# A change to a kernel

A Trainium2 kernel in raw Bass. Each change is traced through the code before it is run; then its result is given, and at the end why.

## The inputs

From the reference program:

~~~python
D_MODEL = 1024
BATCH = 1
SEQ = 256
DEPTH = 2
GRID_W = 64
CTX_LEN = 256
HEAD_DIM = 64
N_SLOTS = D_MODEL // HEAD_DIM
CONV_CH = D_MODEL // 2
CONV_W = 3
NA_HEADS = N_SLOTS // 2
NA_ROWS = 8
NA_COLS = 16
SWA_HEADS = N_SLOTS // 2
SWA_KV_HEADS = max(1, SWA_HEADS // 4)
SWA_WINDOW = 128
BLOCK = 128
DIFF_HEADS = N_SLOTS // 4
D_FF = 256 * math.ceil(8 * D_MODEL / 3 / 256)
N_EXPERTS = 8
TOP_K = 2
D_FF_EXPERT = D_FF // 2
ROPE_THETA = 10000.0
EPS = 1e-6
NEG = -1e30
N_EVEN = (DEPTH + 1) // 2
N_ODD = DEPTH // 2
NA_W = NA_HEADS * HEAD_DIM
EV_Q = 3 * CONV_CH + NA_W
EV_KV = 2 * NA_W
EV_OUT = CONV_CH + NA_W
C_Q = SWA_HEADS * HEAD_DIM
C_KV = SWA_KV_HEADS * HEAD_DIM
D_QK = DIFF_HEADS * 2 * HEAD_DIM
D_V = DIFF_HEADS * 2 * HEAD_DIM
OD_Q = C_Q + D_QK
OD_KV = 2 * C_KV + D_QK + D_V
OD_OUT = C_Q + D_V
DEPTH_2 = 1
A_HEAD_DIM = 64
A_HEADS_PER_GROUP = 4
A_GROUPS = ((128, 1), (512, 4), (2048, 16))
A_HEADS = A_HEADS_PER_GROUP * len(A_GROUPS)
B_HEADS = 8
B_NOPE = 64
def setup_inputs(seed=0):
    out = dict(first_inputs(seed))
    for name, value in second_inputs(seed + 1).items():
        if name != "x":
            out[name + "_2"] = value
    return out
def setup_inputs(seed=0):
    import zlib
    import numpy as np
    out = dict(_drawn_inputs(seed))
    spreads = {}
    factors = {'ev_q_g': 8.0,
     'ev_k_g': 8.0,
     'ev_rpb': 8.0,
     'od_cq_g': 8.0,
     'od_ck_g': 8.0,
     'od_sink': 8.0,
     'od_dq_g': 8.0,
     'od_dk_g': 5.448,
     'od_lam_q1': 3.032,
     'od_lam_k2': 5.406,
     'b_gate_2': 8.0,
     'mla_q_norm_2': 3.251,
     'od_subln_g': 3.112}
    for name, (base, spread) in spreads.items():
        noise = np.random.default_rng([zlib.crc32(name.encode()), seed]).standard_normal(out[name].shape)
        drawn = base * np.exp(spread * noise) if base else spread * noise
        out[name] = jnp.asarray(drawn.astype(out[name].dtype))
    for name, factor in factors.items():
        out[name] = (out[name] * factor).astype(out[name].dtype)
    return out
~~~

## The kernel

This version passes the check below. Parts that the changes do not touch are left out, as marked.

~~~python
import itertools
import math
from collections import Counter
from contextlib import ExitStack
import numpy as np
import concourse.bass as bass
from concourse import mybir
F32 = mybir.dt.float32
R32 = mybir.dt.float32r
U32 = mybir.dt.uint32
I32 = mybir.dt.int32
ALU = mybir.AluOpType
ACT = mybir.ActivationFunctionType
AX = mybir.AxisListType
D = 1024
# ... lines 16 to 18 left out
KT = D // 128
(IDN, SEL, ROPC, ROPS, RAC, RAS, RMC, RMS, COLM, IOT, REV, NCORE) = (
    0, 128, 384, 448, 512, 528, 544, 576, 608, 672, 680, 808)
IOTS, UPPER, ONES, NMOE = 0, 128, 256, 384
SWAM, DILM, NCONST = NCORE + NMOE, NCORE + NMOE + 512, NCORE + NMOE + 2048
CAP = 128
SHAPES = {
# ... lines 26 to 41 left out
WEIGHTS = ("ada_w", "ev_w_in", "ev_w_out", "ffn_w1", "ffn_w3", "ffn_w2", "od_w_in", "od_w_out", "moe_w1", "moe_w3",
# ... lines 43 to 73 left out
    col = np.arange(64)
# ... lines 75 to 94 left out
    def then_inc(self, sem, n):
        return self
class Count:
# ... lines 98 to 101 left out
    wait_ge = sem_inc = value_load = nothing
# ... lines 103 to 106 left out
JOINT = {
# ... lines 108 to 114 left out
    "mod_v": ("grow", "spr", "stq_lo", "msum", "gsum", "gcp"), "mod_a": ("silu", "stq_hi", "cb"),
    "ff_v": ("fth", "fhl", "rt", "tsq", "thl"), "ff_a": ("fsil", "fhh", "trl", "thh"),
    "lam_v": ("tab", "lam_s", "lam_u"), "route_v": ("mdf", "sel", "mcnt"),
    "moe_v": ("hot", "gxt_v", "xgl", "hmul", "htl", "acc", "ypl"), "moe_a": ("pt", "gxt_a", "xgh", "hsil", "hth", "yph"),
# ... lines 119 to 125 stand in the diff
SEM_OF = {name: sem for sem, names in JOINT.items() for name in names}
class Book:
    def __init__(self):
        self.at, self.now, self.sems, self.counting, self.by = {}, Counter(), {}, True, {}
    def did(self, name, *key, by=1):
        sem = SEM_OF.get(name, name)
        self.now[sem] += by
        if self.counting:
            assert (name, *key) not in self.at, (name, key)
            assert self.by.setdefault(sem, self.engine) == self.engine, (name, sem)
            self.at[name, *key] = sem, self.now[sem]
        assert self.at[name, *key] == (sem, self.now[sem]), (name, key)
        return self.sems.get(sem), by
# ... lines 139 to 141 left out
class Due:
    def __init__(self, book, past=()):
        self.book, self.past = book, dict(past)
    def __call__(self, *events):
# ... lines 146 to 148 left out
        for event in events:
            sem, at = self.book.at[event]
            if self.past.get(sem, 0) < at:
                self.past[sem] = out[sem] = at
# ... lines 153 to 155 left out
class Weight:
    def __init__(self, name, shape, at=None, turned=False):
        self.name, self.at, self.turned = name, [(0, n) for n in shape] if at is None else at, turned
    def __getitem__(self, idx):
        idx = idx if isinstance(idx, tuple) else (idx,)
        spans, out = list(self.at), []
        for span in spans:
# ... lines 163 to 169 left out
            else:
                lo, hi, _ = want.indices(b - a)
# ... lines 172 to 183 left out
        at = [p for p in self.at if not (isinstance(p, tuple) and isinstance(p[0], tuple))]
# ... lines 185 to 206 left out
def sub(x, *idx):
    return tuple(y[idx] for y in x)
# ... lines 209 to 213 left out
def _build(nc, ctx, I, cst_d, scr_d, out_d, packed):
    W = {name: Weight(name, SHAPES[name]) for name in WEIGHTS}
    book = Book()
    did = book.did
    FIRST, LAST = 16512, 229344
    def cols(name, col, n, dt=F32, parts=128):
        assert FIRST + 4 * (col + n) <= LAST, (name, col + n)
        return nc.alloc_sbuf_tensor_at(name, [parts, n], dt, offset=FIRST + 4 * col)[:, :]
# ... lines 222 to 236 left out
    H = E0(4 * D)
    h_t = [H[:, t * D:(t + 1) * D] for t in range(4)]
# ... lines 239 to 241 left out
    GBC, SM = E0(2048), E0(384)
    EXPO = E0(8)
    SLOT0 = E0.col
    WORK = SLOT0 + 3 * 4096
# ... lines 246 to 255 left out
    CB0 = (LAST - FIRST) // 4 - 2048
# ... lines 257 to 284 left out
    LF.col = LF0
# ... lines 286 to 305 left out
    A3.col = A30
    XN, XR, XT, SQ = A3.some(2, 512), A3.some(4, 512), A3.some(2, 512), A3.some(2, 512)
    M = Region("moe", WORK)
# ... lines 309 to 313 left out
    IXu, FLG = M(16, U32), M(8, I32)
    SHR = M(16)
    MACC = M.some(2, 1024)
# ... lines 317 to 319 left out
    M.col = M0
    PM = [v3(M(1024, R32), 8) for _ in range(2)]
    XG = v3(M.pair(1024), KT)
    TMG, SILm, HDm = M.some(2, 512), M.some(2, 512), M.some(2, 512)
    HT = v3(M.pair(1408), 11)
# ... lines 325 to 330 stand in the diff
    QA, KA, VA = v3(S(1536), 6), v3(S(1536), 6), v3(S(1536), 2)
    QCT, KCT = v3(S.pair(1024), 4), v3(S.pair(512), 2)
    KPE = S(64)
    XRs, RTs, SQs = S.some(3, 512), S.some(2, 384), S.some(2, 512)
    slot_s = slot(S.col)
# ... lines 336 to 339 left out
    S.col = S0
# ... lines 341 to 344 left out
    QTMS = [QA.rearrange("p c t -> p (c t)")[:, t * 768:(t + 1) * 768] for t in range(2)]
# ... lines 346 to 348 left out
    S.col = S0 + 6144
# ... lines 350 to 352 left out
    S.col = S1
    mixT = v3(S.pair(2048), KT)
    YOs = [GA[t][:, 1024:2048] for t in range(2)]
    JUNK = VA.rearrange("p t f -> p (t f)")[:, 0:512]
    T = Region("mlp", WORK)
    PG2 = T(1024)
# ... lines 359 to 361 left out
    T.col = T0
    HIDt = v3(T.pair(32 * 256), 32)
    RLt, YOt, JK = T.some(4, 512), T.some(2, 1024), T(512)
    slot_t = slot(T.col)
    class Tile:
# ... lines 367 to 371 left out
        def lo(self):
            return v3(slot_lo[self.slot][:, 0:self.k * self.n], self.k)
        def hi(self):
            return v3(slot_hi[self.slot][:, 0:self.k * self.n], self.k)
    TILES = []
    lent = {}
    place, in_use, bank_of, emptied = {}, {}, {}, {}
    def bank(*key):
        return PS[bank_of[key]]
    def empties(key, *events):
        if book.counting:
            emptied.setdefault(key, []).extend(events)
    xs_d = [I["x"][0, 0:128, :], I["x"][0, 128:256, :], I["ctx"][0, 0:128, :], I["ctx"][0, 128:256, :]]
    def col(name, k=0):
        return VT[:, VROW[name] + k:VROW[name] + k + 1]
    SS = SM[:, 40:72]
    SSN = [SM[:, 80 + 8 * i:88 + 8 * i] for i in range(8)]
    NEGM, DEN, RD, WM = SM[:, 144:176], SM[:, 176:208], SM[:, 208:240], SM[:, 240:304]
# ... lines 390 to 393 left out
    def spr(p):
        if p < 2:
            return [("spr", p, hf) for hf in range(2)]
        return [("sprb" if MODS[p][3] else "spr", p)]
# ... lines 398 to 413 left out
    NORM = {
        "a": dict(after="x", free=[],
                  xs=[V[:, 0:1024], V[:, 1024:2048]] + XSa, tm=TMa, out=AT4a, tiles=4, mod=[
            groups("n1a", sc1, sh1, 0), groups("n1a", sc1, sh1, 1)]),
        "f": dict(after=("o", 0), free=[("prod", "o", 0, 1, 3)], xs_free=[("pv", "a0", 31)], xs=XSf, tm=TMf, out=AT4f, tiles=4, mod=[
# ... lines 419 to 427 stand in the diff
        w["out_free"] = w["tm_free"] = w["free"]
        w.setdefault("xs_free", w["free"])
# ... lines 430 to 439 left out
    ODD_UNITS = [(k, t) for k, n in (("cq", 2), ("dq", 2), ("ckv", 4), ("dk", 4)) for t in range(n)]
# ... lines 441 to 454 left out
    def loaded():
        out, held = [], []
        for i, t in enumerate(TILES):
            held.append(i)
            if not t.sums:
                out += held[-1:] + held[:-1]
                held = []
        return out
    def next_tiles(at, *events):
        n = max([place[event] for event in events], default=0)
        busy = max([i for i in range(max(n - 4, 0), n) if not TILES[i].sums], default=0)
        busy = min([busy] + [in_use[event] for event in events if place[event] == n])
        while at["tile"] < len(TILES):
            i, t = at["tile"], TILES[at["tile"]]
            if t.gate != at["gate"] or t.slot not in at["slots"] or i >= n + at["ahead"] or (not t.sums and t.prev is not None and t.prev >= min(n - 1, busy)):
# ... lines 470 to 479 stand in the diff
            body(1)
            at.update(due=outer, gate="")
        with e.Else():
            for name, n in list(book.now.items()):
                if n > before[name]:
                    if before[name]:
                        e.wait_ge(book.sems.get(name), before[name])
                    e.sem_inc(book.sems.get(name), n - before[name])
    def normed(N, p, k):
        return [(f, N, p, k - k % 2) for f in ("nhi", "nlo")]
    def h_done(stage, t):
        if stage == "x":
            return [("d_x",)]
        if stage in ("mix", "mlp"):
            return [("post", stage, t, half) for half in range(2)]
        if stage == "moe":
            return [("moe_h", t)]
        return [("res", stage, half, t) for half in range(2)]
    class Unit:
        def __init__(self, qk, v, group, cols, first, last, n, pre, sink=None, diff=False, skew=False):
# ... lines 500 to 643 left out
    def tensor_program(e):
        due = Due(book)
        state = dict(tile=0, due=due, gate="", sums=iter(()), loads=None, adds=None)
        open_slots, turn_of = [0, 1, 2] + slot_e, Counter()
        last_in, after_slot, holder = {}, {}, {}
        def done(name, *key):
            if book.counting:
                n = place[name, *key] = state["tile"]
                in_use[name, *key] = next((i for i in range(max(n - 8, 0), n) if TILES[i].done is None), n)
            return did(name, *key)
        def use(src, k, n, gate=""):
            i = state["tile"]
            state["tile"] += 1
            if book.counting:
                s = min(state["loads"] or open_slots, key=lambda s: last_in.get(s, s - 100))
                packed.place(src)
                TILES.append(Tile(src, k, n, s, last_in.get(s), gate))
                last_in[s] = i
            t = TILES[i]
            for s, n_ in state["due"](("hi", i), ("lo", i)):
                e.wait_ge(s, n_)
            return t, t.hi(), t.lo()
# ... lines 666 to 683 left out
        def consumed(t, *event):
            t.done = event
            for p, jj in itertools.islice(state["sums"], 1):
                sums(p, jj)
        RINGS = {"8": range(8), "6": range(6), "5": range(5), "4": range(4), "7": (0, 1, 2, 3, 4, 6, 7), "o": (6, 7),
                 "m": (5,), "c": (4, 5), "x": (0, 1, 2, 3), "y": (4, 5, 6, 7)}
        def take(ring, *key):
            r = RINGS[ring]
            b = r[turn_of[ring] % len(r)]
            turn_of[ring] += 1
            if book.counting:
                bank_of[key] = b
            for s, n in state["due"](*emptied.get(holder.get(b), ())):
                e.wait_ge(s, n)
            holder[b] = key
            return PS[b]
        def mm3(out, L, R, start, stop):
            (lh, ll), (rh, rl) = L, R
            e.matmul(out, ll, rh, start=start, stop=False)
            e.matmul(out, lh, rl, start=False, stop=False)
            return e.matmul(out, lh, rh, start=False, stop=stop)
# ... lines 705 to 707 left out
        def proj(key, x, nt, K, src, n, ready, ring="8", stop=True):
            bs = [take(ring, *key, t) for t in range(nt)]
            kc = 2048 // n
            for k0 in range(0, K, kc):
                m = min(kc, K - k0)
                tile, hi, lo = use(src[k0 * 128:(k0 + m) * 128, :], m, n)
                for t in range(nt):
                    for k in range(k0, k0 + m):
                        for s, n_ in state["due"](*ready(t, k)):
                            e.wait_ge(s, n_)
                        p = mm3(bs[t][:, 0:n], x(k, t), sub((hi, lo), slice(None), k - k0), k == 0,
                                stop and k == K - 1)
                    if k0 + m == K and stop:
                        p.then_inc(*done("prod", *key, t))
                if k0 + m < K or not stop:
                    p.then_inc(*done("part", *key, k0))
                    consumed(tile, "part", *key, k0)
                else:
                    consumed(tile, "prod", *key, nt - 1)
            return bs
# ... lines 728 to 742 left out
            consumed(tiles[-1][0], "prod", *key, nt - 1)
# ... lines 744 to 757 left out
            consumed(tile, "prod", *key, (m - 1) // per)
# ... lines 759 to 778 left out
                        consumed(tile, "prod", *key, m - 1)
# ... lines 780 to 794 left out
                                consumed(tile, "prod", "conv", *key)
# ... lines 796 to 930 left out
        x4 = lambda A: (lambda k, t: sub(A, slice(None), k, slice(t * 128, (t + 1) * 128)))
# ... lines 932 to 937 left out
        state.update(sums=iter(SUMS[0:2]), loads=(0, 1), adds=(2,))
# ... lines 939 to 946 left out
        state.update(loads=None, adds=None)
# ... lines 948 to 950 left out
        for half in range(2):
# ... lines 952 to 996 left out
        for half in range(2):
            proj(("o", 1, half), x4(YT), 2, KT, W["od_w_out"][0][:, half * 512:half * 512 + 512], 512,
                 lambda t, k: fin_done("a1", t if k < 4 else 2 + t), "6")
        for k0 in range(0, KT, 2):
# ... lines 1001 to 1043 left out
        def hidden(r, ex, c):
            f0, fw = CH[c]
            bs = {nm: take("8", "h" + nm, r, ex, c) for nm in ("1", "3")}
            for k0 in (0, 4):
                for nm in ("1", "3"):
                    tile, hi, lo = use(W["moe_w" + nm][0, ex, k0 * 128:(k0 + 4) * 128, f0:f0 + fw], 4, fw,
# ... lines 1050 to 1057 left out
        def turn_hidden(r, ex, c):
# ... lines 1059 to 1064 left out
            m.then_inc(*done("hturn", r, ex, c))
        def scatter(r, ex):
            pt = PTm[ex % 2]
            for t in range(2):
                for half in range(2):
                    hs = slice(half * 512, half * 512 + 512)
# ... lines 1071 to 1075 left out
                    m.then_inc(*done("scat", r, ex, t, half))
        def experts(r):
            gather(r, 0)
            for ex in range(8):
# ... lines 1080 to 1086 left out
                yb = [take("8", "y", r, ex, half) for half in range(2)]
                for k0 in range(0, 11, 2):
                    m_ = min(2, 11 - k0)
                    tile, hi, lo = use(W["moe_w2"][0, ex, k0 * 128:(k0 + m_) * 128, :], m_, D, "again" if r else "")
# ... lines 1091 to 1097 left out
                    m.then_inc(*done("y", r, ex, k0))
# ... lines 1099 to 1103 left out
            scatter(r, 7)
        if book.counting:
# ... lines 1106 to 1119 stand in the diff
            if 0 < n < 5:
                for t in range(2):
                    head_turn(("s", n - 1, t), XRs[(2 * (n - 1) + t) % 3], 3, [("srot", n - 1, t)])
        for g, (c0, w_) in enumerate(((2304, 512), (2816, 288))):
            proj(("lat", g), x4(AT2s), 2, KT, w_in[:, c0:c0 + w_], w_, rdy("s"))
# ... lines 1125 to 1137 left out
        for t in range(2):
            for w, src in (("q", QTMS[t]), ("k", KTMS[t])):
                for hb in range(2):
# ... lines 1141 to 1146 left out
                    m.then_inc(*done("mqt", w, t, hb))
        attend("a3")
        for nm, x, k_, st in (("a", OAT, 2, "a2"), ("b", OBT, 4, "a3")):
            for half in range(2):
                proj(("wo" + nm, half), x4(x), 2, k_, W[f"w_o_{nm}_2"][:, half * 512:half * 512 + 512], 512,
                     lambda t, k: fin_done(st, (t, 1) if st == "a2" else t))
        for t in range(2):
# ... lines 1154 to 1161 stand in the diff
        if book.counting:
            open_slots.append(slot_t)
# ... lines 1164 to 1186 stand in the diff
            return at["due"](*events)
        def feed(*events):
            for i, t in next_tiles(at, *events):
                if t.sums:
                    continue
                for s, n in due((f"raw{t.slot}", i)):
                    e.wait_ge(s, n)
                e.activation(t.hi(), t.raw(), ACT.Copy).then_inc(*did("hi", i))
        def norm_square(N, t):
            w = NORM[N]
            for s, n in due(*h_done(w["after"], t), *w["xs_free"]):
                e.wait_ge(s, n)
            e.activation(w["xs"][t], h_t[t], ACT.Square, accum_out=SS[:, t:t + 1]).then_inc(*did("nsq", N, t))
        def norm_scale(N, t):
            for s, n in due(("nrs", N, t)):
                e.wait_ge(s, n)
            e.activation(NORM[N]["xs"][t], h_t[t], ACT.Copy, scale=SS[:, t:t + 1]).then_inc(*did("xn_a", N, t))
# ... lines 1204 to 1209 left out
        def norm_turned(N, p):
            w = NORM[N]
            sc, sh, gains = w["mod"][p]
            for k0 in range(0, KT, 2):
                feed(("nt", N, p, k0))
                c = p * 4 + k0 // 2
                if k0 % 4:
                    for s, n in due(("nt", N, p, k0), *gains, *(tm_free(N, c)), *w["tm_free"]):
                        e.wait_ge(s, n)
                    for k in (k0, k0 + 1):
                        o = slice((k - k0) * 256, (k - k0) * 256 + 256)
                        i_ = bank("nt", N, p, k0)[:, o]
                        if sh is None:
                            m = e.activation(w["tm"][c % 3][:, o], i_, ACT.Copy, scale=sc(k))
                        else:
                            m = e.activation(w["tm"][c % 3][:, o], i_, ACT.Identity, scale=sc(k), bias=sh(k))
                    m.then_inc(*did("ntm_a", N, p, k0))
                    empties(("nt", N, p, k0), ("ntm_a", N, p, k0))
                if k0:
                    norm_hi(N, p, k0 - 2)
            norm_hi(N, p, KT - 2)
        def high(name, key, dst, src, *events):
            for s, n in due(*events):
                e.wait_ge(s, n)
            e.activation(dst, src, ACT.Copy).then_inc(*did(name, *key))
# ... lines 1235 to 1429 left out
        for half in range(2):
            for t in range(2):
                feed(("prod", "o", 1, half, t))
        free = [("prod", "o", 1, 1, 1), ("res", ("o", 1), 1, 1)]
# ... lines 1434 to 1437 left out
        for t in range(2):
            for s, n in due(*h_done(("o", 1), t)):
                e.wait_ge(s, n)
            e.activation(XSm[t], h_t[t], ACT.Square, accum_out=SS[:, t:t + 1]).then_inc(*did("msq", t))
            high("mxh", (t,), XSP[t][0], XSm[t], ("mxn", t))
        for k0 in range(0, KT, 2):
# ... lines 1444 to 1482 left out
        def experts(r):
            gathered(r, 0)
            for ex in range(8):
                silu(r, ex, 0)
# ... lines 1487 to 1492 stand in the diff
                feed(("y", r, ex, 2))
                turned_hi(r, ex, 2)
# ... lines 1495 to 1497 left out
                for half in range(2):
                    high("yph", (r, ex, half), YP[0][:, half * 512:half * 512 + 512], bank("y", r, ex, half),
                         ("y", r, ex, 10), *xg_free(r, ex, "scat", 1, 1))
# ... lines 1501 to 1507 stand in the diff
        e.dma_start(BG[0:1, :], I["b_gate_2"].rearrange("(o n) -> o n", o=1)).then_inc(*did("bg", "row", by=16))
        e.dma_start(PG, I["norm_mix_post_2"].rearrange("(o n) -> o n", o=1).broadcast_to([128, D])).then_inc(
            *did("bg", by=16))
# ... lines 1511 to 1520 stand in the diff
            if t:
                dst = (QA if n_ < 2 else KA)[:, (n_ % 2) * 3:(n_ % 2) * 3 + 3, t * 128:(t + 1) * 128]
                high("sqk_a", (n_, t), dst, v3(bank("ht", "s", n_, t)[:, 0:384], 3), ("ht", "s", n_, t))
# ... lines 1524 to 1549 left out
        for g in range(2):
# ... lines 1551 to 1555 left out
            for t in range(2):
# ... lines 1557 to 1559 left out
                e.activation(SQs[t][:, 0:w_], bank("lat", g, t)[:, 0:w_], ACT.Square,
                             accum_out=SSN[2 * g + t][:, 0:1]).then_inc(*did("lsq", g, t))
# ... lines 1562 to 1602 left out
        for t in range(2):
            for kb in range(2):
# ... lines 1605 to 1630 stand in the diff
            feed(("prod", "mlp1", f0, 0))
            for s, n in due(("prod", "mlp1", f0, 0), *([("tsq", f0 - 4)] if c > 1 else normed_lo("t", 0))):
                e.wait_ge(s, n)
# ... lines 1634 to 1643 stand in the diff
            return at["due"](*events)
        def link():
            at["chain"] += 1
            return did("v", at["chain"])
        def linked():
            return due(("v", at["chain"]))
        def feed(*events):
            n = max([place[event] for event in events], default=0)
            for i, t in next_tiles(at, *events):
                if t.sums:
                    at["owed"].append(i)
                    continue
                while at["owed"] and held_by(at["owed"][0]) <= loaded().index(i):
                    add(9)
                for s, m in due(("hi", i)):
                    e.wait_ge(s, m)
                e.tensor_tensor(t.lo(), t.raw(), t.hi().bitcast(F32), ALU.subtract).then_inc(*did("lo", i))
            while at["sums"] and at["owed"] and at["owed"][0] < n:
                add(at["sums"])
# ... lines 1663 to 1676 left out
        def summed(i, t):
# ... lines 1678 to 1681 left out
            for c in range(2):
                for v in range(nv):
                    k = 2 * jj + c
                    x = GM_OF[p][:, v * 8 + k:v * 8 + k + 1] if gate else MODT_OF[p][:, 2 * k + v:2 * k + v + 1]
                    junk = slot_sum[t.slot][:, (c * nv + v) % 2 * 1024:(c * nv + v) % 2 * 1024 + 1024]
# ... lines 1687 to 1690 left out
                    elif v == nv - 1:
                        m.then_inc(*link())
# ... lines 1693 to 1719 left out
        def means(name, key, x, w_, *events):
            for s, n in due(*events):
                e.wait_ge(s, n)
            e.tensor_scalar(x, x, 1.0 / w_, EPS, ALU.mult, ALU.add).then_inc(*did(name, *key))
        def norm_scale(N, t):
            means("nms", (N, t), SS[:, t:t + 1], D, ("nsq", N, t))
            if t % 2 == 0:
                for s, n in due(("nrs", N, t), ("nsq", N, t)):
                    e.wait_ge(s, n)
                e.tensor_scalar(NORM[N]["xs"][t], h_t[t], SS[:, t:t + 1], None, ALU.mult).then_inc(*did("xn_v", N, t))
# ... lines 1730 to 2028 left out
        at.update(sums=4, ahead=2)
        for half in range(2):
# ... lines 2031 to 2178 left out
        for half in range(2):
# ... lines 2180 to 2191 left out
        for k0 in range(0, KT, 2):
# ... lines 2193 to 2248 left out
        e.tensor_scalar(FLG[:, 0:1], MX[:, 7:8], float(CAP), None, ALU.is_gt).then_inc(*did("flag"))
        def onehots(r):
            iota = CM[:, IOTS:IOTS + 128]
            src = RANK
            if r:
                src = SHR
                e.tensor_scalar(SHR, RANK, float(CAP), None, ALU.subtract).then_inc(*link())
# ... lines 2256 to 2293 left out
        def scattered(r, ex):
            for t in range(2):
                for half in range(2):
                    feed(("scat", r, ex, t, half))
# ... lines 2298 to 2306 stand in the diff
                    m.then_inc(*did("acc", r, ex, t, half))
                    empties(("scat", r, ex, t, half), ("acc", r, ex, t, half))
        def experts(r):
            onehots(r)
            gathered(r, 0)
            for ex in range(8):
                hidden(r, ex, 0)
# ... lines 2314 to 2319 stand in the diff
                feed(("y", r, ex, 2))
                turned_lo(r, ex, 2)
# ... lines 2322 to 2324 left out
                for half in range(2):
                    hs = slice(half * 512, half * 512 + 512)
                    low("ypl", (r, ex, half), YP[1][:, hs], bank("y", r, ex, half), YP[0][:, hs], ("yph", r, ex, half))
                    empties(("y", r, ex, half), ("ypl", r, ex, half))
# ... lines 2329 to 2340 stand in the diff
        norm_scale("s", 1)
        norm_turned("s", 0)
        at["slots"].add(slot_s)
        def rotate(x0, x1, c, sn, tmp, event, *events):
# ... lines 2345 to 2349 left out
            e.tensor_tensor(tmp[3], x1, c, ALU.mult).then_inc(*link())
# ... lines 2351 to 2354 left out
        def rope_copied(n_, t):
            feed(("ht", "s", n_, t))
            if t == 0:
                for s, n in due(("ht", "s", n_, t)):
                    e.wait_ge(s, n)
                dst = (QA if n_ < 2 else KA)[:, (n_ % 2) * 3:(n_ % 2) * 3 + 3, t * 128:(t + 1) * 128]
                e.tensor_copy(dst, v3(bank("ht", "s", n_, t)[:, 0:384], 3)).then_inc(*did("sqk_v", n_, t))
                empties(("ht", "s", n_, t), ("sqk_v", n_, t))
        def lat_turned(g, t):
# ... lines 2364 to 2372 left out
            dst = [d[:, :, t * 128:(t + 1) * 128] for d in (KCT if g else QCT)]
            low("latl", (g, t), dst[1], v3(x[:, 0:w_], w_ // 128), dst[0], ("lath", g, t))
        for n_ in range(6):
# ... lines 2376 to 2380 left out
            for t in range(2):
# ... lines 2382 to 2390 left out
                x4 = XRs[c % 3][:, 0:384].rearrange("p (h f) -> p h f", h=6)
# ... lines 2392 to 2436 left out
        for t in range(2):
            x4 = v3(QTMS[t], 8)
# ... lines 2439 to 2451 left out
        for w in range(2):
            for half in range(2):
                for t in range(2):
                    bk = ("woa" if w == 0 else "wob", half, t)
# ... lines 2456 to 2460 left out
                    e.tensor_tensor(g, g, bank(*bk), ALU.mult).then_inc(*did("mwo", w, half, t))
# ... lines 2462 to 2466 left out
        for t in range(2):
            for kb in range(2):
                feed(("ht", "mix", t, kb))
# ... lines 2470 to 2500 stand in the diff
            feed(("prod", "mlp1", f0, 0))
            for s, n in due(("trl", f0), *([("thl", f0 - 4)] if f0 > 2 else [])):
                e.wait_ge(s, n)
# ... lines 2504 to 2513 stand in the diff
        def bias(p, hf):
            i = (2 * p + hf) % 2
# ... lines 2516 to 2519 left out
            e.dma_start(GROW[i][4:5, :], I["ada_b"][l:l + 1, o:o + 512]).then_inc(*did(f"bias{i}", p, hf, by=16))
        def gate_rows(p):
# ... lines 2522 to 2525 left out
            e.dma_start(rows.rearrange("(r c) -> r c", c=128), G16[0:8 * n_, :]).then_inc(*did("gw", p, by=16))
            for s, n in due(("gw", p), *row_free(p)):
                e.wait_ge(s, n)
            e.dma_start(MODS[p][2], rows.rearrange("(o n) -> o n", o=1).broadcast_to([128, n_ * D])).then_inc(
# ... lines 2530 to 2538 left out
        def residual(stage, half, t, tmp):
            dst = h_t[t][:, half * 512:half * 512 + 512]
            for s, n in due(("rt", stage, half, t), *([("res", ("ff2", 0), half, t)] if stage == ("ff2", 1) else [])):
                e.wait_ge(s, n)
            e.tensor_tensor(dst, dst, tmp, ALU.add).then_inc(*did("res", stage, half, t))
# ... lines 2544 to 2549 left out
        e.dma_start(RP[0:120, 48:79], I["ev_rpb"][0].rearrange("h r c -> (h r) c")).then_inc(*did("rp1", by=16))
        for s, n in due(("rp1",)):
            e.wait_ge(s, n)
        e.dma_start(scr_d["bias"], RP[0:120, :]).then_inc(*did("rp2", by=16))
# ... lines 2554 to 2567 left out
        for half in range(2):
# ... lines 2569 to 2581 left out
        for c, (kind, t) in enumerate(ODD_UNITS):
# ... lines 2583 to 2585 left out
            if t < 2:
                x4 = XN[c % 2][:, 0:w_].rearrange("p (h q r f) -> p h q r f", h=nh, q=2, r=2)
# ... lines 2588 to 2598 left out
        for half in range(2):
            for t in range(2):
                residual(("o", 1), half, t, HEADS["a1"].p[half * 2 + t])
# ... lines 2602 to 2607 stand in the diff
                rsqrt("lrs", (g, t), SSN[2 * g + t][:, 0:1], ("lms", g, t))
        for t in range(2):
            kpe = KPE[:, t * 32:(t + 1) * 32].rearrange("p (o f) -> p o f", o=1).broadcast_to([128, 8, 32])
            for s, n in due(("kper", t), ("score", "a2", 23, 0)):
                e.wait_ge(s, n)
            e.tensor_copy(v3(KTMS[t], 8)[:, :, 64:96], kpe).then_inc(*did("mkr", t))
        for t in range(2):
            rsqrt("prs", ("mix", t), SS[:, 12 + t:13 + t], ("pms", "mix", t))
        for t in range(2):
            norm_rsqrt("t", t)
        for t in range(2):
            rsqrt("prs", ("mlp", t), SS[:, 20 + t:21 + t], ("pms", "mlp", t))
    def sync_program(e):
        at = dict(tile=0, due=Due(book), gate="")
        order = loaded()
        def load_tiles(upto):
            while at["tile"] < upto and TILES[order[at["tile"]]].gate == at["gate"]:
                i = order[at["tile"]]
                t = TILES[i]
                for s, n in at["due"](*([TILES[t.prev].done] if t.prev is not None else lent.get(t.slot, []))):
                    e.wait_ge(s, n)
                w_ = t.k * t.n
                src = bass.AP(tensor=I[t.src.name].tensor, offset=packed.place(t.src), ap=[[w_, 128], [1, w_]])
                e.dma_start(slot_raw[t.slot][:, 0:w_], src).then_inc(*did(f"raw{t.slot}", i, by=16))
                at["tile"] += 1
        load_tiles(place["prod", "l0", "q", 0] + 1)
        for s, n in at["due"](("rp2",)):
            e.wait_ge(s, n)
        for i in range(2):
            for rr in range(2):
                for h in range(8):
                    src = bass.AP(tensor=scr_d["bias"].tensor, offset=(h * 15 + 7 - 2 * i - rr) * 128,
                                  ap=[[1, 64], [128, 4], [1, 64]])
# ... lines 2641 to 2653 stand in the diff
    book.engine = "sync"
    sync_program(Count())
    book.engine = "scalar"
    scalar_program(Count())
    book.engine = "vector"
    vector_program(Count())
    book.engine = "gpsimd"
# ... lines 2661 to 2678 left out
def kernel(**inputs):
# ... lines 2680 to 2693 left out
    scr_d = {"bias": nc.dram_tensor("bias_scratch", (120, 128), F32, kind="Internal").ap(),
             "gates": nc.dram_tensor("gate_scratch", (12, 2 * D), F32, kind="Internal").ap()}
    out_d = nc.dram_tensor("out_0", (1, 256, D), F32, kind="ExternalOutput").ap()
# ... lines 2697 to 2701 left out
~~~

## The check

Each version is built for the chip and then run in the instruction-level simulator with its race detector on. The run must end, and the outputs must be finite and agree with the reference within bounds. A version can fail by a data race, a semaphore race, a deadlock, NaN or inf, wrong values, a read of memory that it has not written, or a refusal by the build. The simulator fills memory that was never written with NaN and refuses most reads of bytes that still belong to an earlier tile.

## Change 1, to the kernel above

~~~diff
--- before.py
+++ after.py
@@ -119,7 +119,7 @@
     "mix_v": ("srot", "sqk_v", "sv_v", "kps", "lms", "latn", "latc", "latl", "kper"),
     "mix_a": ("sx", "sqk_a", "sv_a", "lsq", "lath", "gcopy", "gsig"),
     "mla_v": ("mk", "mv", "mrot", "mq_v", "mwo", "mixed", "mixl"), "mla_a": ("mqc", "mq_a", "mixh"),
-    "post_v": ("pms", "post"),
+    "post_v": ("pms", "post", "pyo"),
     "turn": ("gt", "nt", "ht", "mt", "mqt"), "route": ("router", "rank"), "slot_in": ("gp", "gx", "scat"),
     "mods": ("mod", "spread"),
 }
@@ -325,6 +325,8 @@
     PTm = [M(256, R32) for _ in range(2)]
     YP = M.pair(1024)
     slot_m = [slot(M.col + s * 4096) for s in range(3)]
+    TR = cols("piece", CB0 + 2048 - 64 - NMOE - 512, 512)
+    assert M.col + 3 * 4096 <= CB0 + 2048 - 64 - NMOE - 512
     S = Region("mix", WORK)
     PG, BG = S(1024), GBC
     GA = S.some(2, 2048)
@@ -419,9 +421,9 @@
             groups("n2a", sc2, sh2, 0), groups("n2a", sc2, sh2, 1)]),
         "o": dict(after=("ff2", 1), free=[("prod", "ff2", 1, 1, 3)], xs_free=[("prod", "ff3", 1, 10, 0)], xs=XSo, tm=TMo, out=AT4o, tiles=4, mod=[
             groups("n1b", sc1b, sh1b, 0), groups("n1b", sc1b, sh1b, 1)]),
-        "s": dict(after="moe", free=[("moe_h", 0), ("moe_h", 1)],
+        "s": dict(after="moe", free=[("scat", 1, 7, 1, 1)],
                   xs=XSs, tm=TMs, out=AT2s, tiles=2, mod=[((lambda k: col("norm_mix_pre_2", k)), None, [("vt",)])]),
-        "t": dict(after="mix", free=[("post", "mix", t, h) for t in range(2) for h in range(2)],
+        "t": dict(after="mix", free=[("post", "mix", t, h) for t in range(2) for h in range(2)], xs_free=[("pv", "a3", 15)],
                   xs=XSt, tm=TMt, out=AT2t, tiles=2, mod=[((lambda k: col("norm_mlp_pre_2", k)), None, [("vt",)])]),
     }
     for N, w in NORM.items():
@@ -470,10 +472,11 @@
                 return
             at["tile"] += 1
             yield i, t
-    def again(e, at, body):
+    def ask(e, at):
         for s, n in at["due"](("flag",)):
             e.wait_ge(s, n)
-        taken = e.value_load(FLG[0:1, 0:1], min_val=0, max_val=1)
+        return e.value_load(FLG[0:1, 0:1], min_val=0, max_val=1)
+    def again(e, at, taken, body):
         outer, before = at["due"], Counter(book.now)
         with e.If(taken == 1):
             at.update(due=outer.inner(), gate="again")
@@ -1106,14 +1109,14 @@
             open_slots.extend(slot_m)
             lent.update({s: [("prod", "o", 1, 1, 1), ("res", ("o", 1), 1, 1)] for s in slot_m})
         experts(0)
-        again(e, state, experts)
+        again(e, state, ask(e, state), experts)
         if book.counting:
             for s in slot_m:
                 open_slots.remove(s)
         norm_turn("s", 0)
         if book.counting:
             open_slots.append(slot_s)
-            lent[slot_s] = [("scat", 1, 7, 1, 1), ("moe_h", 1)]
+            lent[slot_s] = [("scat", 1, 7, 1, 1)]
         w_in = W["w_in_2"]
         for n in range(6):
             proj(("s", n), x4(AT2s), 2, KT, w_in[:, n * 384:(n + 1) * 384], 384, rdy("s"))
@@ -1154,8 +1157,8 @@
             for kb in range(2):
                 head_turn(("mix", t, kb), GA[t][:, kb * 512:(kb + 1) * 512], 4, [("mixed", t, kb)])
         for half in range(2):
-            proj(("mixo", half), x4(mixT), 2, KT, W["w_out_2"][:, half * 512:half * 512 + 512], 512,
-                 lambda t, k: [("mixh", t, k // 4), ("mixl", t, k // 4)])
+            (proj_by_token if half else proj)(("mixo", half), x4(mixT), 2, KT, W["w_out_2"][:, half * 512:half * 512 + 512], 512,
+                 lambda t, k: [("mixh", t, k // 4), ("mixl", t, k // 4)], "8")
         if book.counting:
             open_slots.remove(slot_s)
         norm_turn("t", 0)
@@ -1164,23 +1167,31 @@
             lent[slot_t] = [("prod", "mixo", 1, 1), ("post", "mix", 0, 1), ("post", "mix", 1, 1)]
         for f0 in range(0, 32, 2):
             feat(("mlp1", f0), AT2t, W["w_ff1_2"], f0, 2, 256, lambda k: normed("t", 0, k), "4")
-        yb = [take("y", "mlp2", t, half) for t in range(2) for half in range(2)]
-        for k0 in range(0, 32, 2):
-            tile, hi, lo = use(W["w_ff2_2"][k0 * 128:(k0 + 2) * 128, :], 2, D)
-            for t in range(2):
-                for half in range(2):
-                    for k in range(k0, k0 + 2):
-                        for s, n in due(("thh", k0), ("thl", k0)):
-                            e.wait_ge(s, n)
-                        m = mm3(yb[t * 2 + half], sub(HIDt, slice(None), k, slice(t * 128, (t + 1) * 128)),
-                                sub((hi, lo), slice(None), k - k0, slice(half * 512, half * 512 + 512)), k == 0, k == 31)
-                    if k0 == 30:
-                        m.then_inc(*done("prod", "mlp2", t, half))
-            if k0 < 30:
-                m.then_inc(*done("mlp2p", k0))
-                consumed(tile, "mlp2p", k0)
-            else:
-                consumed(tile, "prod", "mlp2", 1, 1)
+        yb = {(t, half): take("y", "mlp2", t, half) for t in range(2) for half in range(2)}
+        def second(tile, hi, lo, k0, t, half):
+            for k in range(k0, k0 + 2):
+                for s, n in due(("thh", k0), ("thl", k0)):
+                    e.wait_ge(s, n)
+                m = mm3(yb[t, half], sub(HIDt, slice(None), k, slice(t * 128, (t + 1) * 128)),
+                        sub((hi, lo), slice(None), k - k0, slice(half * 512, half * 512 + 512)), k == 0, k == 31)
+            return m
+        for k0 in range(0, 26, 2):
+            w = use(W["w_ff2_2"][k0 * 128:(k0 + 2) * 128, :], 2, D)
+            for t, half in yb:
+                m = second(*w, k0, t, half)
+            m.then_inc(*done("mlp2p", k0))
+            consumed(w[0], "mlp2p", k0)
+        held = {}
+        for t, half in yb:
+            for k0 in (26, 28, 30):
+                if k0 not in held:
+                    held[k0] = use(W["w_ff2_2"][k0 * 128:(k0 + 2) * 128, :], 2, D)
+                m = second(*held[k0], k0, t, half)
+                if (t, half) == (1, 1) and k0 < 30:
+                    m.then_inc(*done("mlp2p", k0))
+                    consumed(held[k0][0], "mlp2p", k0)
+            m.then_inc(*done("prod", "mlp2", t, half))
+        consumed(held[30][0], "prod", "mlp2", 1, 1)
     def scalar_program(e):
         at = dict(tile=0, due=Due(book), gate="", ahead=2, slots={0, 1, 2, *slot_e})
         def due(*events):
@@ -1487,6 +1498,8 @@
                 if ex:
                     feed(("scat", r, ex - 1, 1, 1))
                 silu(r, ex, 1)
+                if not r and ex == 1:
+                    at["taken"] = ask(e, at)
                 turned_hi(r, ex, 0)
                 silu(r, ex, 2)
                 turned_hi(r, ex, 1)
@@ -1501,7 +1514,11 @@
             feed(("scat", r, 7, 1, 1))
         at["slots"].update(slot_m)
         experts(0)
-        again(e, at, experts)
+        again(e, at, at["taken"], experts)
+        norm_square("s", 0)
+        norm_square("s", 1)
+        norm_scale("s", 1)
+        norm_turned("s", 0)
         free = [("moe_h", t) for t in range(2)] + [("scat", 1, 7, 1, 1)]
         for s, n in due(*free):
             e.wait_ge(s, n)
@@ -1511,10 +1528,6 @@
         for s, n in due(("moe_h", 0), ("moe_h", 1)):
             e.wait_ge(s, n)
         e.dma_start(MSK2, cst_d[:, DILM:DILM + 1536]).then_inc(*did("msk2", by=16))
-        norm_square("s", 0)
-        norm_square("s", 1)
-        norm_scale("s", 1)
-        norm_turned("s", 0)
         at["slots"].add(slot_s)
         def rope_copied(n_, t):
             feed(("ht", "s", n_, t))
@@ -1605,26 +1618,26 @@
                 feed(("ht", "mix", t, kb))
                 high("mixh", (t, kb), mixT[0][:, kb * 4:kb * 4 + 4, t * 128:(t + 1) * 128], v3(bank("ht", "mix", t, kb), 4),
                      ("ht", "mix", t, kb), ("pv", "a3", 15))
-        def post_square(name, bk, half, junk, cols_, *events):
-            for t in range(2):
-                feed(*events)
-                past = [("psq", name, half, 0)] if t else [("psq", name, 0, 1)] if half else []
-                for s, n in due(*events, *past):
-                    e.wait_ge(s, n)
-                c = t * 2 + half
-                e.activation(junk, bank(*bk(half, t)), ACT.Square,
-                             accum_out=SS[:, cols_ + c:cols_ + c + 1]).then_inc(*did("psq", name, half, t))
-        for half in range(2):
-            post_square("mix", lambda half, t: ("mixo", half, t), half, JUNK, 8, ("prod", "mixo", half, 1))
-        last = [("prod", "mixo", 1, 1)] + [("post", "mix", t, half) for t in range(2) for half in range(2)]
-        for s, n in due(*last):
+        def post_square(name, half, t, b, junk, c, prod, *past):
+            feed(prod)
+            for s, n in due(prod, *past):
+                e.wait_ge(s, n)
+            c += t * 2 + half
+            e.activation(junk, b, ACT.Square, accum_out=SS[:, c:c + 1]).then_inc(*did("psq", name, half, t))
+        post_square("mix", 0, 0, bank("mixo", 0, 0), JUNK, 8, ("prod", "mixo", 0, 0))
+        post_square("mix", 0, 1, bank("mixo", 0, 1), JUNK, 8, ("prod", "mixo", 0, 1), ("psq", "mix", 0, 0))
+        at["ahead"] = 1
+        post_square("mix", 1, 0, bank("mixo", 1, 0), JUNK, 8, ("prod", "mixo", 1, 0), ("psq", "mix", 0, 1))
+        norm_square("t", 0)
+        post_square("mix", 1, 1, bank("mixo", 1, 1), JUNK, 8, ("prod", "mixo", 1, 1), ("psq", "mix", 1, 0))
+        norm_square("t", 1)
+        norm_scale("t", 1)
+        norm_turned("t", 0)
+        at["ahead"] = 2
+        for s, n in due(("prod", "mixo", 1, 1), *[("post", "mix", t, half) for t in range(2) for half in range(2)]):
             e.wait_ge(s, n)
         e.dma_start(PG2, I["norm_mlp_post_2"].rearrange("(o n) -> o n", o=1).broadcast_to([128, D])).then_inc(
             *did("pg2", by=16))
-        norm_square("t", 0)
-        norm_square("t", 1)
-        norm_scale("t", 1)
-        norm_turned("t", 0)
         at["slots"].add(slot_t)
         for f0 in range(0, 32, 2):
             c = f0 // 2
@@ -1634,10 +1647,13 @@
             e.activation(RLt[c % 2], bank("mlp1", f0, 0), ACT.Relu).then_inc(*did("trl", f0))
             empties(("mlp1", f0, 0), ("trl", f0))
             high("thh", (f0,), HIDt[0][:, f0:f0 + 2, :], v3(RLt[2 + c % 2], 2), ("tsq", f0))
-        for k0 in range(0, 30, 2):
+        for k0 in range(0, 26, 2):
             feed(("mlp2p", k0))
-        for half in range(2):
-            post_square("mlp", lambda half, t: ("mlp2", t, half), half, JK, 16, ("prod", "mlp2", 1, 1))
+        past = []
+        for t in range(2):
+            for half in range(2):
+                post_square("mlp", half, t, bank("mlp2", t, half), JK, 16, ("prod", "mlp2", t, half), *past)
+                past = [("psq", "mlp", half, t)]
     def vector_program(e):
         at = dict(tile=0, due=Due(book), gate="", chain=0, ahead=2, sums=0, slots={0, 1, 2, *slot_e}, begun=None, owed=[])
         def due(*events):
@@ -2298,9 +2314,18 @@
                     b, dst = bank("scat", r, ex, t, half), MACC[t][:, half * 512:half * 512 + 512]
                     g = GATE[:, t * 8 + ex:t * 8 + ex + 1]
                     past = [("acc", r, ex - 1, t, half)] if ex else [("acc", 0, 7, t, half)] if r else []
+                    past = past + ([("hpre", t), *spr(11)] if (r, ex) == (0, 7) else [])
                     for s, n in due(("scat", r, ex, t, half), ("sel", t), *past):
                         e.wait_ge(s, n)
-                    if r == 0 and ex == 0:
+                    gates = GBC[:, D + half * 512:D + half * 512 + 512]
+                    if r:
+                        e.scalar_tensor_tensor(out=TR, in0=b, scalar=g, in1=gates, op0=ALU.mult, op1=ALU.mult).then_inc(*link())
+                        for s, n in linked():
+                            e.wait_ge(s, n)
+                        m = e.tensor_tensor(dst, dst, TR, ALU.add)
+                    elif ex == 7:
+                        m = e.scalar_tensor_tensor(out=dst, in0=b, scalar=g, in1=gates, op0=ALU.mult, op1=ALU.mult)
+                    elif ex == 0:
                         m = e.tensor_scalar(dst, b, g, None, ALU.mult)
                     else:
                         m = e.scalar_tensor_tensor(out=dst, in0=b, scalar=g, in1=dst, op0=ALU.mult, op1=ALU.add)
@@ -2314,6 +2339,8 @@
                 if ex:
                     scattered(r, ex - 1)
                 hidden(r, ex, 1)
+                if not r and ex == 1:
+                    at["taken"] = ask(e, at)
                 turned_lo(r, ex, 0)
                 hidden(r, ex, 2)
                 turned_lo(r, ex, 1)
@@ -2329,12 +2356,9 @@
             scattered(r, 7)
         at["slots"].update(slot_m)
         experts(0)
-        again(e, at, experts)
-        for t in range(2):
-            for s, n in due(("acc", 1, 7, t, 0), ("acc", 1, 7, t, 1), *spr(11)):
-                e.wait_ge(s, n)
-            e.tensor_tensor(MACC[t], MACC[t], GBC[:, D:2 * D], ALU.mult).then_inc(*link())
-            for s, n in linked():
+        again(e, at, at["taken"], experts)
+        for t in range(2):
+            for s, n in due(("acc", 1, 7, t, 0), ("acc", 1, 7, t, 1), ("hpre", t)):
                 e.wait_ge(s, n)
             e.tensor_tensor(h_t[t], h_t[t], MACC[t], ALU.add).then_inc(*did("moe_h", t))
         norm_scale("s", 0)
@@ -2470,31 +2494,36 @@
                 dst = [x[:, kb * 4:kb * 4 + 4, t * 128:(t + 1) * 128] for x in mixT]
                 low("mixl", (t, kb), dst[1], v3(bank("ht", "mix", t, kb), 4), dst[0], ("mixh", t, kb))
                 empties(("ht", "mix", t, kb), ("mixl", t, kb))
-        def post(name, bk, c, yo, gn, *events):
-            for t in range(2):
-                m = SS[:, c + 4 + t:c + 5 + t]
-                for s, n in due(*[("psq", name, half, t) for half in range(2)]):
-                    e.wait_ge(s, n)
-                e.tensor_tensor(m, SS[:, c + t * 2:c + t * 2 + 1], SS[:, c + t * 2 + 1:c + t * 2 + 2],
-                                ALU.add).then_inc(*link())
-                means("pms", (name, t), m, D, ("v", at["chain"]))
-                for half in range(2):
-                    hs = slice(half * 512, half * 512 + 512)
-                    for s, n in due(("prs", name, t), *events):
-                        e.wait_ge(s, n)
-                    e.scalar_tensor_tensor(out=yo[t][:, hs], in0=bank(*bk(half, t)), scalar=m, in1=gn[:, hs],
-                                           op0=ALU.mult, op1=ALU.mult).then_inc(*link())
-                    empties(bk(half, t), ("v", at["chain"]))
-                    for s, n in linked():
-                        e.wait_ge(s, n)
-                    e.tensor_tensor(h_t[t][:, hs], h_t[t][:, hs], yo[t][:, hs],
-                                    ALU.add).then_inc(*did("post", name, t, half))
-        for half in range(2):
-            feed(("prod", "mixo", half, 1))
-        post("mix", lambda half, t: ("mixo", half, t), 8, YOs, PG, ("bg",))
+        def post_scaled(name, half, t, bk, yo, gn, *events):
+            hs = slice(half * 512, half * 512 + 512)
+            feed(("prod", *bk))
+            for s, n in due(("prod", *bk), *events):
+                e.wait_ge(s, n)
+            e.tensor_tensor(yo[:, hs], bank(*bk), gn[:, hs], ALU.mult).then_inc(*did("pyo", name, half, t))
+            empties(bk, ("pyo", name, half, t), ("psq", name, half, t))
+        def post(name, t, c, yo):
+            m = SS[:, c + 4 + t:c + 5 + t]
+            for s, n in due(*[("psq", name, half, t) for half in range(2)]):
+                e.wait_ge(s, n)
+            e.tensor_tensor(m, SS[:, c + t * 2:c + t * 2 + 1], SS[:, c + t * 2 + 1:c + t * 2 + 2], ALU.add).then_inc(*link())
+            means("pms", (name, t), m, D, ("v", at["chain"]))
+            for half in range(2):
+                hs = slice(half * 512, half * 512 + 512)
+                for s, n in due(("prs", name, t), ("pyo", name, half, t)):
+                    e.wait_ge(s, n)
+                e.scalar_tensor_tensor(out=h_t[t][:, hs], in0=yo[:, hs], scalar=m, in1=h_t[t][:, hs], op0=ALU.mult,
+                                       op1=ALU.add).then_inc(*did("post", name, t, half))
+        for t in range(2):
+            post_scaled("mix", 0, t, ("mixo", 0, t), YOs[t], PG, ("bg",))
+        at["ahead"] = 1
+        post_scaled("mix", 1, 0, ("mixo", 1, 0), YOs[0], PG)
+        post("mix", 0, 8, YOs[0])
         norm_scale("t", 0)
+        post_scaled("mix", 1, 1, ("mixo", 1, 1), YOs[1], PG)
+        post("mix", 1, 8, YOs[1])
         norm_scale("t", 1)
         norm_turned("t", 0)
+        at["ahead"] = 2
         at["slots"].add(slot_t)
         for f0 in range(0, 32, 2):
             r, q = RLt[(f0 // 2) % 2], RLt[2 + (f0 // 2) % 2]
@@ -2504,10 +2533,12 @@
             e.tensor_tensor(q, r, r, ALU.mult).then_inc(*did("tsq", f0))
             dst = [x[:, f0:f0 + 2, :] for x in HIDt]
             low("thl", (f0,), dst[1], v3(q, 2), dst[0], ("thh", f0))
-        for k0 in range(0, 30, 2):
+        for k0 in range(0, 26, 2):
             feed(("mlp2p", k0))
-        feed(("prod", "mlp2", 1, 1))
-        post("mlp", lambda half, t: ("mlp2", t, half), 16, YOt, PG2, ("pg2",))
+        for t in range(2):
+            for half in range(2):
+                post_scaled("mlp", half, t, ("mlp2", t, half), YOt[t], PG2, ("pg2",))
+            post("mlp", t, 16, YOt[t])
     def gpsimd_program(e):
         at = dict(due=Due(book))
         due = at["due"]
@@ -2602,6 +2633,13 @@
         for t in range(2):
             rsqrt("mrs", (t,), SS[:, t:t + 1], ("mms", t))
         for t in range(2):
+            for s, n in due(("acc", 0, 6, t, 0), ("acc", 0, 6, t, 1), *spr(11)):
+                e.wait_ge(s, n)
+            e.tensor_tensor(MACC[t], MACC[t], GBC[:, D:2 * D], ALU.mult).then_inc(*did("hgate", t))
+            for s, n in due(("hgate", t)):
+                e.wait_ge(s, n)
+            e.tensor_tensor(h_t[t], h_t[t], MACC[t], ALU.add).then_inc(*did("hpre", t))
+        for t in range(2):
             norm_rsqrt("s", t)
         for g in range(2):
             for t in range(2):
@@ -2641,13 +2679,15 @@
                     o = BREV[i][rr * 64:rr * 64 + 64, h * 256:h * 256 + 256].rearrange("p (j c) -> p j c", j=4)
                     e.dma_start(o, src).then_inc(*did("brev", *([] if (i, rr, h) == (1, 1, 7) else [i, rr, h]), by=16))
         load_tiles(len(TILES))
-        again(e, at, lambda r: load_tiles(len(TILES)))
+        again(e, at, ask(e, at), lambda r: load_tiles(len(TILES)))
         load_tiles(len(TILES))
         for t in range(2):
-            for s, n in at["due"](*h_done("mlp", t)):
-                e.wait_ge(s, n)
-            e.dma_start(out_d[0, t * 128:(t + 1) * 128, :], h_t[t]).then_inc(*did("out", t, by=16))
-        for s, n in at["due"](("out", 1)):
+            for half in range(2):
+                hs = slice(half * 512, half * 512 + 512)
+                for s, n in at["due"](("post", "mlp", t, half)):
+                    e.wait_ge(s, n)
+                e.dma_start(out_d[0, t * 128:(t + 1) * 128, hs], h_t[t][:, hs]).then_inc(*did("out", t, half, by=16))
+        for s, n in at["due"](("out", 1, 1)):
             e.wait_ge(s, n)
     book.engine = "tensor"
     tensor_program(Count())
~~~

### Trace

1. Hunks in order.
- `JOINT`: `pyo` joins `post_v`.
- `TR`: 512 fp32 columns at CB0+2048-64-384-512, with an assert.
- `NORM`: "s" is freed by `("scat", 1, 7, 1, 1)`; "t" gets `xs_free=[("pv", "a3", 15)]`.
- `again` is split into `ask` and `again`.
- Tensor: `ask` call, `lent[slot_s]` shortened, `mixo` half 1 by `proj_by_token`, `mlp2` last three tiles token by token.
- Scalar: `ask` at ex 1, "s" norm moved ahead of the DMAs, `post_square` unrolled with the "t" norm interleaved, `mlp2` squares per bank.
- Vector: `scattered` applies gates for (0,7) and round 1, `ask` at ex 1, `moe_h` shortened, `post` split into `post_scaled` and `post`, "t" norm interleaved.
- GpSimd: new `hgate`/`hpre` loop.
- Sync: `ask`, output in four half-row DMAs.

2. `TR` space. (229344-16512)/4 = 53208 columns, so CB0 = 51160 and TR covers 52248..52760, below LAST. The assert keeps `slot_m` under 52248. What else lives in the 2048 columns from CB0 is left out.

3. MoE arithmetic. Experts 0..6 accumulate in MACC; GpSimd waits `("acc", 0, 6, t, 0/1)`, multiplies by GBC, waits `hgate`, and adds to h (`hpre`). Vector's (0,7) waits `("hpre", t)` and overwrites MACC with b*g*gates. Round 1 adds b*g*gates through TR. `moe_h` adds the rest. The sum is the old one. Is it circular? `acc 0 6` is issued in the ex=7 trip, before `scattered(0, 7)`, and the GpSimd entry just before the new loop is the `mrs` rsqrt for the router, already needed. It closes at `past + ([("hpre", t), *spr(11)] ...)`. Operands of GpSimd are all SBUF, and the wait on `hgate` orders its two instructions. TR's stt output is waited on through `linked()` before the add reads it; the next stt follows that reader on one strict-FIFO Vector queue, and there the Trainium skill has the next op wait until the pipe empties.

4. `ask` early. Scalar and vector wait on `flag`, written by vector before `onehots(0)`, so at ex 1 it can be met. FLG is read earlier than before, after its one printed write. If round 1 is not taken, the Else adds the counts. No fault.

5. "s" norm. `norm_square` still waits `moe_h t` through `h_done`. The looser `free` matters only if XSs, TMs or AT2s overlap MACC; those offsets are left out. The PG and BG DMAs still wait on `moe_h`, which follows `hpre`, so the gates in GBC are finished with before BG is written.

6. `mlp2` on the tensor queue. k0 = 0..24 gives 13 tiles; 26, 28, 30 are held. (0,0) calls `use` three times, later tokens reuse them. `mlp2p` 26 and 28 fire at (1,1), on different matmuls from `prod`. Could tile 30 go unfed while scalar waits? `post_square` calls `feed(prod)` before its wait, and so does `post_scaled`; place of `prod mlp2 0 0` is past tile 30. Three slots are held at once and at least slots 0, 1, 2 and `slot_t` are open. It closes.

7. Scalar and vector reads of the mixo and mlp2 banks. `post_scaled` waits `("prod", *bk)` and then reads `bank(*bk)`; `post_square` waits the same prod and reads the same bank. Formerly vector read after `prs`, which follows both `psq`. Now nothing orders scalar's read against vector's. The Trainium skill, on PSUM, says that a ScalarE read and a VectorE read of one bank and quadrant at once collide on the chip. So this is a real hazard; whether the detector counts two reads is not shown. Reuse is guarded: `empties(bk, pyo, psq)`.

8. "t" norm order on vector. Issue order after `at["ahead"] = 1`:
`post_scaled("mix", 1, 0, ...)`, `post("mix", 0, ...)`, `norm_scale("t", 0)`, `post_scaled("mix", 1, 1, ...)`, `post("mix", 1, ...)`, `norm_scale("t", 1)`.
`norm_scale("t", 0)` calls `means("nms", ...)` and then, since `t % 2 == 0`, waits `("nrs", N, t)`, that is `nrs t 0`.
Who raises `nrs t 0`? GpSimd, whose tail is unchanged: `for t in range(2): rsqrt("prs", ("mix", t), SS[:, 12 + t:13 + t], ("pms", "mix", t))` and only then `for t in range(2): norm_rsqrt("t", t)`.
So GpSimd's order is prs mix 0, prs mix 1, nrs t 0, nrs t 1.

9. Run it by hand.
- Vector does pms mix 0; GpSimd does prs mix 0; vector finishes post mix 0 halves 0 and 1.
- Scalar's `norm_square("t", 0)` sees those and raises nsq t 0.
- Vector does nms t 0, then waits nrs t 0.
- GpSimd's next is prs mix 1, whose given event is `("pms", "mix", 1)`.
- That is raised by `means("pms", (name, t), ...)` inside `post("mix", 1, ...)`, behind vector's present wait.

Vector waits for GpSimd's third item, GpSimd waits at its second for vector's later item.

10. Can anything break the ring? The body of `rsqrt` is left out, but it is handed `("pms", "mix", t)` as its input event, and its operand SS[:, 13] is produced by that very instruction. Without that wait the value would be wrong before this change too. GpSimd's waits sit in its one instruction stream, so `norm_rsqrt("t", 0)` cannot overtake. Vector's does not either. Previously the one `post("mix", ...)` call did both tokens before `norm_scale("t", 0)`, so pms mix 1 was already out. The last diff hunk of GpSimd touches only the "s" region, so the order stays.

11. Remaining places. `mlp` post: GpSimd prs mlp 0, 1 match vector's `post` t 0, 1. The output DMAs wait `post mlp t half` each, and the final wait is on `("out", 1, 1)`, on one semaphore fed by four DMAs; all four have incremented only at its full count of 64.

12. Weighing. Step 9 holds on every schedule: vector and GpSimd wait on each other after the first token's mix residual. Step 7 comes slightly earlier in time, but it is a possible overlap of two reads, and its detection is not shown. The forecast is a deadlock, found as a stopped simulation.

Verdict before the run: it deadlocks (chance of passing: 4 in 100).

### Result

The version failed with a data race.

~~~text
PsumBankConflict: PSUM bank conflict (core 0): DVE READ(ps4) and the earlier Activation READ(ps4) both use PSUM bank 4, partitions 0-31, and nothing orders them: the earlier instruction is Activation instruction #795 and engine DVE is only synchronized with Activation instructions through #794.
Prior Instruction I-15666 : ACT Activation wait:S[s_prod]>=145 out=[dt.float32@mix6__239_set:[[1536, 128], [1, 512]], dt.float32@keep10__58_set+48:[[384, 128], [1, 1]]] in=[dt.float32@ps4_set:[[512, 128], [1, 512]], 0, 1, 0] func=ActivationFunctionType.Square  update:S[s_psq]++1
Current Instruction I-19589 : DVE TensorTensor wait:S[s_bg]>=32 out=[dt.float32@mix2__235_set+1024:[[2048, 128], [1, 512]]] in=[dt.float32@ps4_set:[[512, 128], [1, 512]], dt.float32@mix1__234_set:[[1024, 128], [1, 512]]] op=AluOpType.mult  update:S[s_post_v]++1
~~~

## Trying a fix

Step 7 found it: Activation #795 squares ps4 into keep10+48, `mixo 0 0`, while DVE's `pyo` multiply reads ps4, ordered only through #794. `post_scaled` must wait for that bank's `psq`, in mix and mlp. Step 9's GpSimd ring also needs `nrs t 0` before `prs mix 1`.

~~~diff
--- before.py
+++ after.py
@@ -2498,5 +2498,5 @@
             hs = slice(half * 512, half * 512 + 512)
             feed(("prod", *bk))
-            for s, n in due(("prod", *bk), *events):
+            for s, n in due(("prod", *bk), ("psq", name, half, t), *events):
                 e.wait_ge(s, n)
             e.tensor_tensor(yo[:, hs], bank(*bk), gn[:, hs], ALU.mult).then_inc(*did("pyo", name, half, t))
@@ -2652,5 +2652,4 @@
         for t in range(2):
             rsqrt("prs", ("mix", t), SS[:, 12 + t:13 + t], ("pms", "mix", t))
-        for t in range(2):
             norm_rsqrt("t", t)
         for t in range(2):
~~~

Each multiply now follows the square of its own bank, and scalar squares the banks in vector's order, so no ring forms: `psq mix 1 1` needs only `post mix 0`, which vector has issued earlier. GpSimd's order becomes prs 0, nrs 0, prs 1, nrs 1, matching vector. No semaphore total changes. The remaining risk is a later overlap the first stop hid, such as XSt against JUNK or YOs, whose offsets are left out. Chance of passing: 82 in 100.

The patched version passed the check.

The pass confirms that the two hunks together clear the race and that no ring stops the run; neither hunk was tested alone, and no chip ran them. It is a cure that gives up the same-bank overlap of the two readers. The forecast says "`psq mix 1 1` needs only `post mix 0`"; it also waits for `("prod", "mixo", 1, 1)` and `("psq", "mix", 1, 0)`. Both come without a ring.

## Why change 1 failed

The deciding rule is the Trainium skill's, on the PSUM page: two engines in one bank and quadrant must be ordered, reads included. ScalarE read against VectorE read raised `PSUM_COLLISION` on 20 of 20 executes, and colliding readers mostly got wrong data, so a run on the chip is spoiled where the two overlap. The list in `empties` orders only the bank's next taker. Before the change, `prs` stood between the readers.

For the ring, the rule is that an engine's waits are met in its program order, so the orders of engines that wait on each other must not close a cycle.

The trace in hindsight. Step 7 found the pair, then set it aside because "whether the detector counts two reads is not shown", and step 12 ranked it as "a possible overlap of two reads". The check's text already lists a race detector, and the PSUM page counts reads against reads. A missing order needs no lucky timing, and the pair comes before `post("mix", 0, ...)`, where step 9's ring starts, so the race is met first.

The ring can be read from the printed calls, though the bodies of `rsqrt` and `norm_rsqrt` are left out. The failing version was not run to that point, and the patched version has no such ring, so no run shows the deadlock itself.

Step 3 also closed the reuse of `TR` by queue order and a drained pipe. The VectorE page says that a next op that is not held starts earlier, so the drained pipe does not support that close. The stale results it measures are reads after writes. The patched version passed with this write after a read in place, which says nothing of the chip. `TR` is used in round 1 alone, so a run that does not take that round does not test it.

To carry over. When a change lets two engines read a PSUM bank straight after the matmul, look for waits that order the readers against each other, directly or through another engine, as `prs` did here. A list of events that guards the bank's next owner does not order them, and on trn2 two engines' reads of one bank and quadrant collide when they overlap in time. When one engine's steps are interleaved anew, check that the engines it waits on issue theirs in an order that closes no ring with its own.
